# A change to a kernel

A Trainium2 kernel in raw Bass. Each change is traced through the code before it is run; then its result is given, and at the end why.

## The inputs

From the reference program:

~~~python
D_MODEL = 2048
BATCH = 1
SEQ = 256
DEPTH = 2
N_EVEN = (DEPTH + 1) // 2
N_ODD = DEPTH // 2
Q_BLOCK = 128
EPS = 1e-6
NEG_INF = -1e30
NSA_HEADS = 8
NSA_KV_HEADS = 2
NSA_GROUP = NSA_HEADS // NSA_KV_HEADS
NSA_HEAD_DIM = 128
CMP_LEN = 32
CMP_STRIDE = 16
CMP_HIDDEN = 256
SLC_LEN = 64
SLC_TOPN = 16
WINDOW = 512
MLA_HEADS = 8
MLA_Q_RANK = 512
MLA_KV_RANK = 512
MLA_NOPE = 128
MLA_ROPE = 64
MLA_V = 128
ROPE_THETA = 10000.0
FOX_HEADS = 16
FOX_HEAD_DIM = D_MODEL // FOX_HEADS
REL_BUCKETS = 32
REL_MAX_DIST = 4096
FFN_HIDDEN = ((8 * D_MODEL + 2) // 3 + 255) // 256 * 256
EVEN_SPLITS = (NSA_HEADS * NSA_HEAD_DIM, 3 * 2 * NSA_KV_HEADS * NSA_HEAD_DIM, 3 * NSA_HEADS,
               MLA_Q_RANK, MLA_KV_RANK, MLA_ROPE)
EVEN_IN = sum(EVEN_SPLITS)
EVEN_MIX = NSA_HEADS * NSA_HEAD_DIM + MLA_HEADS * MLA_V
FOX_SPLITS = (D_MODEL, D_MODEL, D_MODEL, FOX_HEADS, D_MODEL)
FOX_IN = sum(FOX_SPLITS)
kernel_name = 'hybrid_nsa_mla_fox_trunk'
~~~

The reference program's inputs, by name, type and shape:

~~~text
x: float32 [1, 256, 2048]
c: float32 [1, 2048]
positions: int32 [1, 256]
rel_bias: float32 [32, 8]
ada_w: float32 [2, 2048, 12288]
ada_b: float32 [2, 12288]
norm_mix: float32 [2, 2048]
norm_ffn: float32 [2, 2048]
ffn_w1: float32 [2, 2048, 5632]
ffn_w3: float32 [2, 2048, 5632]
ffn_w2: float32 [2, 5632, 2048]
even_w_in: float32 [1, 2048, 3672]
even_w_out: float32 [1, 2048, 2048]
nsa_gate_b: float32 [1, 24]
nsa_cmp_pos_k: float32 [1, 32, 128]
nsa_cmp_w1_k: float32 [1, 4096, 256]
nsa_cmp_w2_k: float32 [1, 256, 128]
nsa_cmp_pos_v: float32 [1, 32, 128]
nsa_cmp_w1_v: float32 [1, 4096, 256]
nsa_cmp_w2_v: float32 [1, 256, 128]
mla_q_norm: float32 [1, 512]
mla_w_uq: float32 [1, 512, 1536]
mla_kv_norm: float32 [1, 512]
mla_w_ukv: float32 [1, 512, 2048]
fox_w_in: float32 [1, 2048, 8208]
fox_w_out: float32 [1, 2048, 2048]
fox_f_b: float32 [1, 16]
fox_q_norm: float32 [1, 128]
fox_k_norm: float32 [1, 128]
final_norm: float32 [2048]
~~~

## The kernel

This version passes the check below. Parts that the changes do not touch are left out, as marked.

~~~python
from contextlib import ExitStack
import numpy as np
import concourse.bass as bass
import concourse.mybir as mybir
F32, F32R, BF16, I32 = mybir.dt.float32, mybir.dt.float32r, mybir.dt.bfloat16, mybir.dt.int32
ALU, ACT, AX = mybir.AluOpType, mybir.ActivationFunctionType, mybir.AxisListType
P, T, D, FF = 128, 256, 2048, 5632
KT = D // P
EPS, NEG = 1e-6, -1e30
# ... lines 10 to 15 stand in the diff
ADA_ORDER = [((layer, seg), kt) for layer, seg, a, b in (
    (0, G1, 0, 16), (0, SC2, 0, 16), (0, SH2, 0, 16), (0, G2, 0, 16),
    (1, SH1, 0, 8), (1, SC1, 0, 16), (1, SH1, 8, 16), (1, SC2, 0, 16), (1, G1, 0, 16), (1, SH2, 0, 16), (1, G2, 0, 16))
    for kt in range(a, b)]
ADA_DONE = {vec: n + 1 for n, (vec, kt) in enumerate(ADA_ORDER) if kt == KT - 1}
ADA_APART = (1, SH1)
ADA_BEFORE = dict(zip([v for v in ADA_DONE if v != ADA_APART][1:], [v for v in ADA_DONE if v != ADA_APART]))
# ... lines 23 to 73 left out
        self.name, self.i, self.units, self.buf, self.before = name, i, units, buf, before
# ... lines 75 to 79 left out
    def tick(self, ins, key, by=1):
# ... lines 81 to 88 left out
class Plan:
# ... lines 90 to 93 left out
    def unit(self, kind, **kw):
        u = Unit(kind, self.s, {"w": self.w, "a": self.a, "r": self.r}[kind], self.w, self.a, self.r, **kw)
        self.s += 1
        self.w += kind == "w"
        self.a += kind == "a"
        self.r += kind == "r"
        self.kinds.append(kind)
        return u
    def chunk(self, name, i, weights, ada=0, buf=None, early=()):
        units, done = [], 0
        for j, (src, nk, cols, kt0) in enumerate(weights):
            units.append(early[j] if j < len(early) else self.unit("w", src=src, nk=nk, cols=cols, kt0=kt0))
            while done < ada * (j + 1) // len(weights):
                units.append(self.unit("a"))
# ... lines 108 to 112 left out
class Up:
    def __init__(self, plan, layer, part, first, n, ada):
        self.vec = ADA_ORDER[plan.a][0] if ada else None
        assert not ada or ADA_ORDER[plan.a][1] == 0
        self.layer, self.first, self.n, self.ada = layer, first, n, ada
        self.key = ("up", layer, part)
        self.peel = int(part == 0)
        self.na = 4 if ada else 0
        self.s0, self.w0, self.a0, self.before = plan.s, plan.w, plan.a, list(plan.last)
        self.first_units = []
        self.pattern = []
        for j in range(8):
            self.pattern.append(("w", j))
            if ada and j >= 4:
                self.pattern.append(("a", j - 4))
        assert len(self.pattern) % RING == 0
        assert plan.kinds[-RING:] == ["w"] * RING
        for i in range(n):
            for kind, j in self.pattern:
                u = plan.unit(kind, nk=4, cols=512)
                if i == 0 and kind == "w" and j < 2:
                    self.first_units.append(u)
        plan.last = [self.key + ("gate",), self.key + ("up",), None]
    def at(self, kind, j):
        return self.pattern.index((kind, j))
class Machine:
    def __init__(self, nc, t, ctx, known):
        self.nc, self.known, self.signals = nc, known, {}
        self.ctx = ctx
        def sb(name, shape, dt=F32):
            return ctx.enter_context(nc.sbuf_tensor(name, shape, dt))
        def overlay(*groups):
            size, made = 0, []
            for group in groups:
                with ExitStack() as one:
                    made.append([one.enter_context(nc.sbuf_tensor(n, s, d)) for n, s, d in group])
# ... lines 149 to 158 left out
        ((self.AHI, self.ALO), (_, self.XG), (self.O, self.KN, self.RP, self.KRO, self.HCT, self.KCT, self.VCN)) = overlay(
            [("AHI", [P, KT, T], F32R), ("ALO", [P, KT, T], F32R)],
            [("XG_ROOM", [P, KT, T], F32), ("XG", [P, KT, T], F32)],
            [("O", [P, 16, T], F32), ("KN", [P, 8, T], F32), ("RP", [P, 2, 8, 64], F32), ("KRO", [P, 2, P], F32),
             ("HCT", [P, 2, 2, 30], F32), ("KCT", [P, 32], F32), ("VCN", [P, 2, P], F32)])
        (self.GHI, self.GLO), (self.PRO,), (self.XT, self.CQH, self.CQL), (_, self.QN), (self.KT_F, self.V_F) = overlay(
            [("GHI", [P, KT, T], F32R), ("GLO", [P, KT, T], F32R)],
# ... lines 166 to 190 left out
        self.COND = sb("COND", [P, KT])
        self.GS = sb("GS", [P, 4, KT])
        self.SHM = sb("SHM", [P, 4, KT])
        self.MD = sb("MD", [P, KT])
# ... lines 195 to 229 left out
        self.PS = ctx.enter_context(nc.psum_tensor("PS", [P, 8, 512], F32))
        self.ID, self.UT, self.ONE = (self.CON[:, c:c + P] for c in (C_ID, C_UT, C_ONE))
# ... lines 232 to 245 left out
    def half(self, bank=7):
        return self.PS[:, bank, :].rearrange("p (j t) -> p j t", t=T)
    def eo_half(self, e):
        return self.half(2 if e < 2 else 7)
    def acc(self, buf):
# ... lines 251 to 261 left out
    def make_plan(self, t):
        plan = self.plan = Plan()
        def rows(w, cols, n, per=4, tiles=KT):
# ... lines 265 to 269 left out
        def scale_unit(g, i):
            self.scales.append(plan.unit("r", vec=(0, SC1), kt=4 * i, kt0=512 * g))
            self.prologue += [self.scales[-1], ("shift", g, i)]
        def weight_unit(c, g):
            src, nk, cols, kt0 = rows(win, 512 * c, 512)[g]
            opening[c].append(plan.unit("w", src=src, nk=nk, cols=cols, kt0=kt0))
            self.prologue.append(opening[c][-1])
# ... lines 277 to 280 left out
            scale_unit(g, 1)
            scale_unit(g, 2)
            weight_unit(0, g)
            weight_unit(1, g)
            scale_unit(g, 3)
        weight_unit(2, 3)
        self.even_in = [plan.chunk("even_in", i, rows(win, 512 * i, 512), buf=i, early=opening[i]) for i in range(3)]
# ... lines 288 to 302 stand in the diff
            self.out_order += [early[n % 2][-1]] + self.out_ada[-1]
        self.even_out = [plan.chunk("out0", i, rows(wout, 512 * i, 512), (0, 0, 5, 0)[i], early=early[i] if i < 2 else ()) for i in range(4)]
        def ffn(layer, ada_up, ada_down):
            parts = []
            for k, (first, n) in enumerate(((0, 4), (4, 4), (8, 3))):
                up = Up(plan, layer, k, first, n, ada_up[k])
                down = []
                for i in range(4):
                    ws = [(t["ffn_w2"][layer][512 * (first + c):512 * (first + c + 1), 512 * i:512 * i + 512]
                           .rearrange("(k p) n -> p k n", p=P), 4, 512, 4 * ((c + 1) % n)) for c in range(n)]
                    down.append(plan.chunk(f"down{layer}{k}", i, ws, ada_down[k][i]))
                parts.append((up, down))
# ... lines 315 to 318 left out
        self.fox_at = {kp: s for s, kp in enumerate(self.fox_kind)}
        first = [[], []]
        for g in range(4):
            for s in range(2):
                src, nk, cols, kt0 = rows(fin, D * s, 512)[g]
                first[s].append(plan.unit("w", src=src, nk=nk, cols=cols, kt0=kt0))
        self.fox_in = []
        for s, (kind, part) in enumerate(self.fox_kind):
            weights = rows(fin, 3 * D, 16, per=KT) if kind == "f" else rows(fin, D * "qkv".index(kind) + 512 * part, 512)
            self.fox_in.append(plan.chunk("fox", s, weights, 1, buf=2 if kind == "f" else s % 2 if s < 2 else (s + 1) % 2, early=first[s] if s < 2 else ()))
        self.fox_first = sorted(self.fox_in[0].w + self.fox_in[1].w, key=lambda u: u.s)
        self.fox_g = [plan.chunk("fox_g", i, rows(fin, 3 * D + 16 + 512 * i, 512), (3, 2, 3, 2)[i], buf=i % 2) for i in range(4)]
        self.fox_out = [plan.chunk("out1", i, rows(fout, 512 * i, 512), (3, 3, 3, 0)[i], buf=i % 2) for i in range(4)]
        during = {("fox", 4): 0, ("fox", 5): 1, ("fox", 7): 2, ("fox", 8): 3, ("fox", 10): 4, ("fox", 11): 5, ("fox_g", 0): 6, ("fox_g", 1): 7}
        self.pair_in = {key: 12 + p for key, p in during.items()}
        self.ffns.append(ffn(1, (True, False, False), (none, none, none)))
        assert plan.a == len(ADA_ORDER) and plan.r == KT + 8
# ... lines 336 to 339 left out
        self.in_rows = {k: v for k, v in self.finish_at.items() if v[1] not in (G1, G2)}
        self.ahead = {1: self.ffns[0][0][0].first_units, 2: self.fox_first[:2], 3: self.ffns[1][0][0].first_units}
        self.first_unit = {units[0].n for units in self.ahead.values()}
# ... lines 343 to 351 left out
        for layer in range(2):
            order += [("norm", 2 * layer + 1, g) for g in range(4)]
            for k in range(3):
                order += [("up", layer, k), ("up", layer, k, "last")]
            if layer == 0:
                order += [("norm", 2, g) for g in range(4)] + [("fox", s) for s, (kind, _) in enumerate(self.fox_kind) if kind in "qk"]
                order += [("fox_g", i) for i in range(4)]
        self.before_batch = dict(zip(order[1:], order[:-1]))
    def buffer_used(self, u):
        return u.n - (3 if u.n - 1 in self.first_unit else 2 if u.n - 2 in self.first_unit or u.n in self.swapped else 1)
    def freed_by(self, key):
# ... lines 363 to 366 left out
            return ("silu_done", key) if key[-1] == "gate" else ("st_ready", key[:3] + ("last",))
        if name == "mla":
            return ("heads_kept", key)
        if name == "fox":
            return ({"q": "st_ready", "k": "st_ready", "v": "heads_kept", "f": "fz_ready"}[self.fox_kind[i][0]], key)
        if name == "fox_g":
            return ("og_ready", key)
# ... lines 374 to 381 stand in the diff
        if key[0] == "norm":
            return ("tf_ready", key + (None,))
        if key in (("even_in", 5), ("even_in", 6)):
            return ("tf_ready", key)
        if key[0] in ("eo", "up", "fox_g"):
            return ("lo_split", key)
        if key == ("cmp", 1):
# ... lines 389 to 398 left out
def sync_program(block, nc, t, out, m):
    @block.sync
    def _(sp):
        kinds = m.plan.kinds
        def load(u):
            if u.s >= RING:
                if kinds[u.s - RING] == "r":
                    sp.wait_ge(m["row_used"].sem, u.r_before - sum(k == "r" for k in kinds[u.s - RING + 1:u.s]))
                elif kinds[u.s - RING] == "w":
                    sp.wait_ge(m["lo_ready"].sem, u.w_before - sum(k == "w" for k in kinds[u.s - RING + 1:u.s]))
                else:
                    sp.wait_ge(m["ada_used"].sem, u.a_before - sum(k == "a" for k in kinds[u.s - RING + 1:u.s]))
            slot, full = u.s % RING, m.raw_full[u.s % RING]
            if u.src is None:
                (layer, seg), kt = u.vec, u.kt
                if u.kind == "r":
                    at = D * seg + u.kt0
                    src = t["ada_w"][layer][P * kt:P * kt + 512, at:at + 512].rearrange("(k p) n -> p k n", p=P)
                    sp.dma_start(m.RAW[:, slot, :].rearrange("p (k n) -> p k n", n=512), src).then_inc(full, 16)
                    return
                sp.dma_start(m.RAW[:, slot, :], t["ada_w"][layer][P * kt:P * kt + P, D * seg:D * seg + D]).then_inc(full, 16)
                return
            dst = m.w_view(m.RAW, u).rearrange("p (k n) -> p k n", n=u.cols)
            if isinstance(u.src, tuple):
                sp.dma_start(dst[:, :, 0:24], u.src[0]).then_inc(full, 16)
                m[f"kr_full{slot}"].tick(sp.dma_start(dst[:, :, 24:88], u.src[1]), u.kt0, 16)
            else:
                sp.dma_start(dst, u.src).then_inc(full, 16)
        def load_chunks(chunks):
            for c in chunks:
                for u in c.units:
                    load(u)
        def load_up(up):
            w1, w3 = t["ffn_w1"][up.layer], t["ffn_w3"][up.layer]
            layer, seg = up.vec or (0, 0)
            def turn(i, first):
                for j, (kind, n) in enumerate(up.pattern):
# ... lines 436 to 442 left out
                        sp.wait_ge(m["ada_used"].sem, i * 4 + (up.a0 + k + 1 - 4 * ago))
                    slot = (up.s0 + j) % RING
                    if kind == "a":
                        at = slice(P * n, P * n + P) if first else bass.ds(i * (4 * P) + P * n, P)
                        sp.dma_start(m.RAW[:, slot, :], t["ada_w"][layer][at, D * seg:D * seg + D]).then_inc(m.raw_full[slot], 16)
# ... lines 448 to 462 left out
        def wait(name, key):
            sp.wait_ge(m[name].sem, m[name].at(key))
        m["vec_full"].tick(sp.dma_start(m.VC[:], t["vectors"][:, :]), 0, 16)
        for n, u in enumerate(m.prologue):
            if isinstance(u, tuple):
                load_shift(*u[1:])
            else:
# ... lines 470 to 478 stand in the diff
                    m["w2c_full"].tick(sp.dma_start(m.W2C[:, i], t[name][0].rearrange("(k p) n -> p k n", p=P)), "all", 16)
        load_chunks(m.mla_in)
        for u in m.out_order:
            load(u)
        load_chunks(m.even_out[2:])
        for up, down in m.ffns[0]:
            load_up(up)
            load_chunks(down)
        for u in sorted(m.fox_in[0].units + m.fox_in[1].units, key=lambda u: u.s):
            load(u)
# ... lines 489 to 493 left out
        for tb in range(2):
            for half, name in enumerate(("result", "result_act")):
                cols = slice(1024 * half, 1024 * half + 1024)
# ... lines 497 to 499 left out
def gpsimd_program(block, nc, t, out, m):
    @block.gpsimd
    def _(pool):
        def wait(name, key):
            pool.wait_ge(m[name].sem, m[name].at(key))
        last_use = [("bias_kept", 5), ("y_added", ("out0", 3)), ("y_added", ("down02", 3)), ("y_added", ("out1", 3))]
        for k, (layer, seg) in enumerate(GATES):
            wait(*last_use[k])
            for q in range(4):
                row = t["ada_b"][layer:layer + 1, D * seg + 512 * q:D * seg + 512 * q + 512]
# ... lines 510 to 520 left out
def scalar_program(block, nc, t, out, m):
    @block.scalar
    def _(act):
        A = nc.scalar.activation
        def wait(name, key):
            act.wait_ge(m[name].sem, m[name].at(key))
# ... lines 527 to 547 left out
        def run(chunks, first=lambda c: None, second=lambda c: None, then=(), between=lambda c, j: None, last=None):
            for i, c in enumerate(chunks):
# ... lines 550 to 552 left out
                if c.key in m.in_rows:
                    vrows_kept(m.in_rows[c.key])
# ... lines 555 to 634 left out
        m["silu_done"].tick(A(m.COND[:], m.VC[:, V_C:V_C + KT], ACT.Silu), "cond")
# ... lines 636 to 655 left out
        def even_first(c):
# ... lines 657 to 661 left out
            if c.i < 5:
                wait(*(("bias_sum", 5) if c.i < 2 else ("t_done", ("even_in", 0 if c.i == 2 else c.i - 1))))
                m["st_copied"].tick(A(m.S2[:] if c.i == 1 else m.ST[:], m.acc(c.buf), ACT.Copy), c.key)
                if c.i >= 3:
                    m["nv_ready"].tick(A(m.NV[:, c.i - 3], m.acc(c.buf)[:, :, 256:512], ACT.Copy), c.key)
            else:
                squares(c.key, lambda tb: m.acc(c.buf)[:, tb, :], lambda tb: m.S2[:, tb, :])
# ... lines 669 to 701 left out
        act.wait_ge(m["row_used"].sem, m.cmp_in[1][-1].n + 1)
        m["st_copied"].tick(A(m.ST[:, :, 0:256], m.PS[:, 0, :].rearrange("p (i n) -> p i n", i=2), ACT.Copy), ("cmp", 1))
        def mla_evict(i):
# ... lines 705 to 707 left out
            heads = m.acc(c.buf)[:, :, 0:c.w[0].cols].rearrange("p b (h n) -> p b h n", h=2)
# ... lines 709 to 711 left out
        def mla_keep(i):
            wait("t_done", ("mla", i))
            dst, h = (m.QN, 2 * i) if i < 4 else (m.KN, 2 * (i - 4))
            m["qk_kept"].tick(A(dst[:, h:h + 2, :], m.half(), ACT.Copy), ("mla", i))
# ... lines 716 to 795 left out
        def ffn(parts, key, then, come, norm_in):
            for k, (up, down) in enumerate(parts):
# ... lines 798 to 807 left out
                def hidden(i, first):
                    if first:
# ... lines 810 to 820 left out
                        A(m.S2[:], m.acc(0), ACT.Silu).then_inc(silu.sem, 1)
# ... lines 822 to 830 left out
                    A(m.S2[:], m.acc(0), ACT.Silu).then_inc(silu.sem, 1)
# ... lines 832 to 844 left out
                for c in down:
                    prep(c, (0, 1))
                    if c.key in m.in_rows:
                        vrows_kept(m.in_rows[c.key])
# ... lines 849 to 863 left out
        def fox_first(c):
# ... lines 865 to 867 left out
            if c.key[0] == "fox_g":
                if c.i:
                    wait("st_ready", ("fox_g", c.i - 1))
                m["og_ready"].tick(A(m.S2[:], m.acc(c.buf), ACT.Sigmoid), c.key)
                return
            kind, part = m.fox_kind[c.i]
            if kind == "v":
                m["heads_kept"].tick(A(m.V_F[:, part], m.acc(c.buf), ACT.Copy), c.key)
# ... lines 876 to 883 left out
        def fox_squares(c):
# ... lines 885 to 889 left out
            m["sq_ready"].tick(A(m.S2[:], m.acc(c.buf), ACT.Square), c.key)
# ... lines 891 to 931 left out
def tensor_program(block, nc, t, out, m):
    @block.tensor
    def _(pe):
        mm, turn = nc.tensor.matmul, nc.tensor.transpose
        def wait(name, key):
            pe.wait_ge(m[name].sem, m[name].at(key))
# ... lines 938 to 964 left out
        def unit(c, j, stat, ready, rows=(0, 1)):
            u = c.w[j]
            if j == 0 and c.before:
                wait(*m.freed_by(c.before))
            if ready:
                wait(*ready)
            pe.wait_ge(m["lo_ready"].sem, u.n + 1)
            if c.key in (("even_in", 7), ("fox", m.fox_at["f", 0])):
                turned_product(u, stat, m.acc(c.buf)[0:u.cols, 0, 0:T], j == 0, j == len(c.w) - 1).then_inc(m["w_used"].sem, 1)
                return
            ins = product(u.n, u.nk, u.cols, stat, lambda tb: m.acc(c.buf)[0:P if len(rows) == 2 else 30, tb, 0:u.cols],
                          j == 0, j == len(c.w) - 1, rows)
            ins.then_inc(m["w_used"].sem, 1)
        def finish(v, blocks=range(KT)):
            if v in GATES:
                vector_rows(v)
# ... lines 981 to 989 stand in the diff
                wait("t_read", ("fox", m.fox_at["k", 3]))
            pe.wait_ge(m["ada_used"].sem, ADA_DONE[v])
            for q in range(4):
                ins = mm(m.PS[32 * q:32 * q + 32, 6, :], m.ONE[:, 0:32], m.adder(v)[:, 512 * q:512 * q + 512], start=True, stop=True)
            m["ada_sum"].tick(ins, (v, 3))
        def vector_columns(v):
            wait("vrows_kept", v)
            for c in range(4):
                at = m.PS[:, 6, 0:KT].rearrange("p (q c) -> p q c", c=4)[:, :, c]
# ... lines 999 to 1013 left out
        def staged(key, starts, k=0, tile=None):
            tile = m.ST if tile is None else tile
            batch(key, [(m.tps(k)[:, j, P * tb:P * tb + P], tile[:, tb, s:s + P], P)
                        for j, s in enumerate(starts) for tb in range(2)], k)
# ... lines 1018 to 1027 left out
        def rows_turn(c, n, tb):
            wait("y_added", m.rows_key(c, tb))
            if tb == 0:
                wait("xg_kept", ("norm", n, 1))
                if c.key in m.finish_at:
                    wait("sum_read", m.finish_at[c.key])
# ... lines 1034 to 1037 left out
        def spread(n, tb):
# ... lines 1039 to 1041 left out
            m["spread_done"].tick(mm(m.PS[:, 4 + tb, 0:P], m.ONE, m.DG[:, tb, :], start=True, stop=True), (n, tb))
        def last_two(c, stat, ready):
            n, count = m.norm_of[c.key[0]], len(c.w)
            for tb in range(2):
                for j in (count - 2, count - 1):
# ... lines 1047 to 1051 left out
                    ins = product(u.n + (j == count - 1), u.nk, u.cols, stat(u), lambda tb: m.acc(c.buf)[:, tb, :], False, j == count - 1, (tb,),
                                  (lambda: spread(n, 0)) if tb and j == count - 1 and n != "final" else None, 1, apart=j == count - 2)
                    if tb:
                        ins.then_inc(m["w_used"].sem, 1)
                        if j == count - 2 and n != "final":
                            rows_turn(c, n, 0)
                    elif j == count - 1:
                        m["half_done"].tick(ins, c.key)
        def first_unit(c, n, u_n, dst, beside=None):
            whi, wlo = (w[:].rearrange("p (k n) -> p k n", n=512) for w in (m.WSH, m.WSL))
            for tb in range(2):
# ... lines 1063 to 1068 left out
                if tb == 0:
                    rows_turn(c, n, 1)
                    if n == 2:
                        finish((1, SC2), range(0, 8))
                        spread(n, 1)
                        finish((1, SC2), range(8, KT))
# ... lines 1075 to 1077 left out
        def opening_unit(c, j):
# ... lines 1079 to 1083 left out
            for k in range(4):
                kt = u.kt0 + k
                wait("lo_split", ("norm", 0, kt))
                for tb in range(2):
                    xh, xl = (a[:, kt, P * tb:P * tb + P] for a in (m.AHI, m.ALO))
                    dst = m.acc(c.buf)[:, tb, :]
                    mm(dst, xh, whi[:, k, :], start=kt == 0, stop=False)
                    mm(dst, xh, wlo[:, k, :], start=False, stop=False)
                    ins = mm(dst, xl, whi[:, k, :], start=False, stop=kt == KT - 1)
            ins.then_inc(m["w_used"].sem, 1)
        def run(chunks, stat, ready, after=lambda c: None, rows=(0, 1), between=lambda c, j: None):
            for i, c in enumerate(chunks):
                if c.key in m.finish_at:
                    if c.i == 3:
                        wait("xg_kept", ("norm", m.norm_of[c.key[0]], 1))
                    (vector_rows if c.key in m.in_rows else finish)(m.finish_at[c.key])
                out = c.key[0] in m.norm_of
                for j, u in enumerate(c.w):
                    if j == 2 and c.key in m.in_rows:
                        vector_columns(m.in_rows[c.key])
# ... lines 1104 to 1107 left out
                    unit(c, j, stat(c, u), ready(c, j), rows)
# ... lines 1109 to 1136 left out
        def spread_both():
            wait("diag_ready", 0)
            m["spread_done"].tick(mm(m.PS[:, 5, 0:T], m.ONE, m.DGF, start=True, stop=True), 0)
        def scale_rows(g, i):
# ... lines 1141 to 1148 left out
            m["row_used"].tick(ins, ("ada", u.n))
            if i == 3:
                m["row_used"].noted["row", g] = m["row_used"].value
        def columns(g):
# ... lines 1153 to 1158 left out
            for j in range(4):
                at = 512 * g + P * j
                ins = mm(m.PS[:, 7, KT + 4 * g + j:KT + 4 * g + j + 1], m.ACC[:, at:at + P], m.ONE[:, 0:1], start=True, stop=True)
# ... lines 1162 to 1194 left out
        def cmp_unit(n):
            i, u = n // 4, m.cmp_in[n // 4][n % 4]
# ... lines 1197 to 1202 left out
        def scores(p):
            name, h0 = m.pairs[p]
            if 2 <= p < 8:
                wait("l_ready", p - 2)
            for j in range(2):
                h = h0 + j
                bank = m.PS[:, m.score_bank(p) + j, :]
                for tb in range(2):
# ... lines 1211 to 1217 left out
                    ins = mm(bank[:, at:at + n], q, k, start=True, stop=not extra)
                    if extra:
                        ins = mm(bank[:, at:at + n], *extra, start=False, stop=True)
# ... lines 1221 to 1229 left out
        def values(p):
            name, h0 = m.pairs[p]
            wait("pt_ready", p)
            if p > 0:
                wait("o_ready", p - 1)
            bank = m.PS[:, m.value_bank(p), :]
            for j in range(2):
                h = h0 + j
                if name == "mla":
                    v = [m.MV[:, s, h, :] for s in range(2)]
                else:
                    g = h // 4
                    v = [m.NV[:, name == "win", s, P * g:P * g + P] for s in range(2)]
                pt = m.PT[:, p % 2, j, :]
                mm(bank[:, 256 * j:256 * j + P], pt[:, 0:P], v[0], start=True, stop=True)
                o = bank[:, 256 * j + P:256 * j + 256]
                mm(o, pt[:, P:2 * P], v[0], start=True, stop=False)
                ins = mm(o, pt[:, 2 * P:3 * P], v[1], start=False, stop=True)
            m["pv_done"].tick(ins, p)
        wait(*m.freed_by(("even_in", 6)))
        scores(0)
        finish((0, G1))
# ... lines 1252 to 1259 left out
        for p in range(8):
            if p < 7:
                scores(p + 1)
            if p:
                values(p - 1)
# ... lines 1265 to 1271 left out
        values(7)
        def mla_unit(i):
# ... lines 1274 to 1277 left out
            unit(c, 0, halves(m.CQH, m.CQL, 0 if i < 4 else 4), ("lo_split", ("even_in", 5 if i < 4 else 6)))
        def mla_turn(i):
# ... lines 1280 to 1282 left out
            for j in range(2):
                for tb in range(2):
                    ins = turn(m.half()[:, j, P * tb:P * tb + P], m.ST[:, tb, P * j:P * j + P], m.ID)
            m["t_done"].tick(ins, ("mla", i))
        def rope_turn(r):
# ... lines 1288 to 1291 left out
            for j in range((2, 2, 1)[r]):
                for tb in range(2):
                    pair = 2 * r + j - 1
                    src = flat(m.RR[:, tb, 2 * pair:2 * pair + 2, :]) if pair >= 0 else m.KRO[:, tb, :]
# ... lines 1296 to 1305 left out
        def cmp_values(half):
            if half:
# ... lines 1308 to 1310 left out
            for n in range(8):
                h, tb = 4 * half + n // 2, n % 2
                ins = mm(m.PS[:, 4 + n // 4, P * (n % 4):P * (n % 4) + P], m.PTC[tb][:, P * h:P * h + P], m.VCN[0:15, half, :], start=True, stop=True)
            m["cmp_pv"].tick(ins, half)
# ... lines 1315 to 1340 left out
        mla_turn(2)
        cmp_turn(1)
        mla_unit(4)
        mla_turn(3)
        cmp_values(0)
        mla_unit(5)
        mla_turn(4)
# ... lines 1348 to 1354 stand in the diff
        rope_turn(1)
        def eo_turn(e):
            if e == 0:
                wait("heads_kept", ("mla", 6))
            elif e == 2:
                wait("qk_kept", ("mla", 7))
            else:
                wait("lo_split", ("eo", e - 1))
            wait(*(("o_ready", 4 + e) if e >= 4 else ("cmp_o", e // 2)))
            for j in range(2):
# ... lines 1365 to 1371 stand in the diff
            wait("lo_split", ("eo", 2 * j + half))
            pe.wait_ge(m["lo_ready"].sem, u.n + 1)
            whi, wlo = (w[:, u.n % 2, :].rearrange("p (k n) -> p k n", n=512) for w in (m.WHI, m.WLO))
            for k in (2 * half, 2 * half + 1):
                for tb in range(2):
                    xh, xl = (a[:, u.kt0 + k, P * tb:P * tb + P] for a in (m.GHI, m.GLO))
                    dst = m.acc(c.buf)[:, tb, :]
# ... lines 1379 to 1388 stand in the diff
        rope_turn(2)
# ... lines 1390 to 1395 stand in the diff
        wait("heads_kept", ("mla", 7))
        wait("qk_kept", ("rope", 2))
        values(8)
        scores(9)
        out_unit(1, 0, 0)
        eo_turn(3)
        out_unit(1, 0, 1)
        turn_p(9)
        out_unit(0, 1, 0)
        values(9)
        scores(10)
        out_unit(0, 1, 1)
        eo_turn(4)
        out_unit(1, 1, 0)
        eo_turn(5)
        out_unit(1, 1, 1)
        turn_p(10)
        out_unit(0, 2, 0)
        values(10)
        scores(11)
        out_unit(0, 2, 1)
# ... lines 1417 to 1424 stand in the diff
        out_unit(0, 3, 1)
        out_unit(1, 3, 1)
        x_turn(1, 0)
        run(m.even_out[2:], lambda c, u: halves(m.GHI, m.GLO, u.kt0), lambda c, j: ("lo_split", ("eo", 7)))
        def ffn(parts, come, n_norm):
            for k, (up, down) in enumerate(parts):
                st, td = m["st_ready"], m["t_done"]
                s0, st0, lo0 = m["silu_done"].at(up.key + ("base",)), st.at(up.key) - up.peel, m["lo_split"].at(up.key) - up.peel
                if up.key in m.finish_at:
                    finish(m.finish_at[up.key])
# ... lines 1435 to 1437 left out
                def hidden(i, first):
                    for j in range(8):
# ... lines 1440 to 1445 left out
                        if first and j == 0:
                            def beside(tb):
                                wait("y_read", m.rows_key(come, tb))
                                pe.wait_ge(m["lo_ready"].sem, up.w0 + 2)
                                return product(up.w0 + 1, 4, 512, halves(m.AHI, m.ALO, 0), lambda tb: m.acc(1)[:, tb, :], True, False, (tb,),
                                               None if tb else lambda: spread(n_norm, 1))
                            pe.wait_ge(m["lo_ready"].sem, up.w0 + 1)
                            first_unit(come, n_norm, up.w0, lambda tb: m.acc(0)[:, tb, :], beside)
# ... lines 1454 to 1460 left out
                        product(up.w0 + j, 4, 512, halves(m.AHI, m.ALO, 4 * g), lambda tb: m.acc(buf)[:, tb, :],
# ... lines 1462 to 1477 left out
                for c in down:
                    if c.key in m.finish_at:
                        if c.i == 3:
                            wait("xg_kept", ("norm", n_next, 1))
                        (vector_rows if c.key in m.in_rows else finish)(m.finish_at[c.key])
                    for j, u in enumerate(c.w):
                        if j == 2 and c.key in m.in_rows:
                            vector_columns(m.in_rows[c.key])
# ... lines 1486 to 1493 left out
                        unit(c, j, halves(m.GHI, m.GLO, u.kt0), None)
# ... lines 1495 to 1499 left out
        def fox_scores(p):
# ... lines 1501 to 1503 left out
            for j in range(2):
                h = m.pairs[p][1] + j
                bank = m.PS[:, 4 + j, :]
                for tb in range(2):
                    qs, n, at = slice(P * tb, P * tb + P), P + P * tb, P * tb
                    mm(bank[:, at:at + n], m.QT_F[:, h, qs], m.KT_F[:, h, 0:n], start=True, stop=False)
                    mm(bank[:, at:at + n], m.HEADB[0:96, h:h + 1].to_broadcast([96, P]), m.CUMB[:, 0:n], start=False, stop=False)
                    ins = mm(bank[:, at + n - P:at + n], m.IDB[:], m.NEGB[:], start=False, stop=True)
# ... lines 1512 to 1529 left out
        def cumulate():
            wait("ls_kept", 0)
            mm(m.PS[:, 4, 0:16], m.UT, m.Z[:, 3, 0, :], start=True, stop=True)
            mm(m.PS[:, 4, 16:32], m.ONE, m.Z[:, 3, 0, :], start=True, stop=False)
# ... lines 1534 to 1565 left out
        def fox_opening():
            q, k, f = m.fox_in[:3]
            for j, u in enumerate(m.fox_first):
# ... lines 1569 to 1573 left out
                if j == 1:
                    wait("sum_read", (1, SC2))
                pe.wait_ge(m["lo_ready"].sem, u.n + 1)
                if j == 0:
                    first_unit(m.ffns[0][2][1][3], 2, u.n, lambda tb: m.acc(0)[:, tb, :])
                    continue
                product(u.n, 4, 512, halves(m.AHI, m.ALO, u.kt0), lambda tb: m.acc(c.buf)[:, tb, :], g == 0, g == 3).then_inc(m["w_used"].sem, 1)
            unit(f, 0, halves(m.AHI, m.ALO, 0), None)
# ... lines 1582 to 1585 left out
def vector_program(block, nc, t, out, m):
    @block.vector
    def _(dve):
        V = nc.vector
        TS, TT, STT = V.tensor_scalar, V.tensor_tensor, V.scalar_tensor_tensor
        def wait(name, key):
            dve.wait_ge(m[name].sem, m[name].at(key))
# ... lines 1593 to 1605 left out
        def ada(u):
            v, kt, acc = u.vec, u.kt, m.adder(u.vec)
            dve.wait_ge(m.raw_full[u.s % RING], 16 * (u.s // RING + 1))
            raw = m.RAW[:, u.s % RING, :]
            if kt == 0:
                if v in ADA_BEFORE:
                    wait("ada_sum", (ADA_BEFORE[v], 3))
                TS(acc[:], raw, m.COND[:, 0:1], None, ALU.mult).then_inc(m["ada_used"].sem, 1)
            else:
                dve.wait_ge(m["ada_used"].sem, u.n)
                STT(out=acc[:], in0=raw, scalar=m.COND[:, kt:kt + 1], in1=acc[:], op0=ALU.mult, op1=ALU.add).then_inc(m["ada_used"].sem, 1)
        def finish(v):
            layer, seg = v
            n = 2 * layer + (seg >= SH2)
            if v in GATES:
                wait("grow_bias", GATES.index(v))
                wait("ada_sum", (v, 3))
# ... lines 1623 to 1629 stand in the diff
                m["sum_read"].tick(TT(m.SHM[:, n, :], total, bias, ALU.add), (layer, seg))
                dve.wait_ge(m["sum_read"].sem, m["sum_read"].value)
                m["sh_ready"].tick(V.tensor_copy(m.MARK, m.SHM[:, n, 0:1]), n)
                dve.wait_ge(m["sh_ready"].sem, m["sh_ready"].value)
            else:
                gain = m.VC[:, (V_MIX if seg == SC1 else V_FFN) + KT * layer:][:, 0:KT]
                m["sum_read"].tick(TT(m.MD[:], total, bias, ALU.add), (layer, seg))
                dve.wait_ge(m["sum_read"].sem, m["sum_read"].value)
                m["gs_ready"].tick(STT(out=m.GS[:, n, :], in0=m.MD[:], scalar=1.0, in1=gain, op0=ALU.add, op1=ALU.mult), n)
                dve.wait_ge(m["gs_ready"].sem, m["gs_ready"].value)
        def chunk_done(c):
            dve.wait_ge(m["w_used"].sem, c.w[-1].n + 1)
        def run(chunks, first=lambda c: None, second=lambda c: None, then=(), between=lambda c, j: None, last=None, before=None):
            for i, c in enumerate(chunks):
                seen = 0
                for u in c.units:
                    if u.kind == "a":
                        ada(u)
# ... lines 1648 to 1655 left out
                    if seen == (4 if c.key in m.in_rows else 1) and c.key in m.finish_at:
                        finish(m.finish_at[c.key])
# ... lines 1658 to 1692 left out
        def shift(g, i):
            n = 4 * g + i
            dve.wait_ge(m.pro_full[n % RING], 16 * (n // RING + 1))
            acc = m.ACC[:, 512 * g:512 * g + 512]
            for k in range(4):
                kt = 4 * i + k
                src, by = m.PRO[:, n % RING, 512 * k:512 * k + 512], m.COND[:, kt:kt + 1]
                if kt == 0:
                    ins = TS(acc, src, by, None, ALU.mult)
                else:
                    dve.wait_ge(m["shift_step"].sem, m["shift_step"].value)
                    ins = STT(out=acc, in0=src, scalar=by, in1=acc, op0=ALU.mult, op1=ALU.add)
# ... lines 1705 to 1712 left out
        for a, (src, rest) in enumerate(((m.DL, m.DL2), (m.DL2, m.DL3), (m.DL3, None))):
# ... lines 1714 to 1750 left out
        def opened(g):
            wait("columns", g)
            at = slice(4 * g, 4 * g + 4)
            bias = m.VC[:, V_ADA:V_ADA + 6 * KT].rearrange("p (s k) -> p s k", k=KT)[:, :, at]
            TT(m.SHM[:, 0, at], m.PS[:, 7, KT + 4 * g:KT + 4 * g + 4], bias[:, SH1], ALU.add)
# ... lines 1756 to 1806 left out
        def even_first(c):
            if c.i == 7:
                chunk_done(c)
                m["gk_kept"].tick(V.tensor_copy(m.GK, m.acc(c.buf)[0:88, 0, 0:T]), c.key)
            elif c.i >= 5:
                inverse_root(c.key, 2, 512)
                wait("t_done", m.before_batch[c.key])
                for tb in range(2):
                    m["st_ready"].tick(TS(m.ST[:, tb, :], m.acc(c.buf)[:, tb, :], m.RS[:, 3, tb:tb + 1], None, ALU.mult), c.key)
# ... lines 1816 to 1821 left out
        def blocks():
            link(V.memset(m.BF[:, :, :, 30:32], 0.0))
            for i in range(2):
                at = (V_PK, V_PV)[i]
                for g in range(2):
                    for half in range(2):
                        l0 = 16 * half
# ... lines 1829 to 1862 left out
        def logits(p):
# ... lines 1864 to 1868 left out
            bank = m.score_bank(p)
            src, dst = m.PS[:, bank:bank + 2, 0:384], m.L[:, b]
# ... lines 1871 to 1882 left out
            m["l_ready"].tick(ins, p)
            dve.wait_ge(m["l_ready"].sem, m["l_ready"].value)
# ... lines 1885 to 1887 left out
        def outputs(p):
            name, h0 = m.pairs[p]
            b = p % 2
            wait("exp_done", p)
            link(V.reciprocal(m.RC[:, b, :], m.SM[:, b, :]))
            ps = m.PS[:, m.value_bank(p), :]
            if name in ("sel", "win"):
                gate = m.GATES[:].rearrange("p b (h c) -> p h b c", c=3)[:, h0:h0 + 2, :, 1 + (name == "win")]
                rc = m.RC[:, b, :].rearrange("p (h b) -> p h b", h=2)
                wait("gates_ready", 0)
                link(TT(rc, rc, gate, ALU.mult))
                wait("pv_done", p)
                for j in range(4):
                    o, by = m.O[:, h0 + j // 2, P * (j % 2):P * (j % 2) + P], m.RC[:, b, j:j + 1]
                    if name == "sel":
                        ins = TS(o, ps[:, P * j:P * j + P], by, None, ALU.mult)
                    else:
                        ins = STT(out=o, in0=ps[:, P * j:P * j + P], scalar=by, in1=o, op0=ALU.mult, op1=ALU.add)
                    m["o_ready"].tick(ins, p)
            else:
                wait("pv_done", p)
                dst = m.QT_F[:, h0:h0 + 2, :] if name == "fox" else m.O[:, 8 + h0:10 + h0, :]
                m["o_ready"].tick(TT(dst.rearrange("p h (b d) -> p (h b) d", b=2), ps.rearrange("p (a d) -> p a d", a=4),
                                     m.RC[:, b, :].unsqueeze(2).to_broadcast([P, 4, P]), ALU.mult), p)
        finish((0, G1))
        logits(0)
        latent_low(m.even_in[6])
        wait("gk_turned", 0)
        gk = m.PS[:, 4, 0:T].rearrange("p (b n) -> p b n", b=2)
        V.tensor_copy(m.KRR[:], gk[:, :, 24:88])
        m["gates_in"].tick(TT(m.GATES[:], gk[:, :, 0:24], m.GB[:].unsqueeze(1).to_broadcast([P, 2, 24]), ALU.add), ("even_in", 7))
# ... lines 1919 to 1925 stand in the diff
        dve.wait_ge(m["row_used"].sem, m.cmp_in[1][-1].n + 1)
        lo(mla[0])
        outputs(7)
        lc = m.L[:, 0, 0, 0:240]
        lc3, lc4 = lc.rearrange("p (a n) -> p a n", n=15), lc.rearrange("p (b h n) -> p b h n", b=2, h=8)
        bc = m.S2[:, 0, 0:240]
        bc4 = bc.rearrange("p (b h n) -> p b h n", b=2, h=8)
# ... lines 1933 to 1936 left out
        for u in mla_ada[0]:
            ada(u)
# ... lines 1939 to 1942 left out
        for u in mla_ada[1]:
            ada(u)
# ... lines 1945 to 1953 left out
        for u in mla_ada[2]:
            ada(u)
# ... lines 1956 to 1963 left out
        def cmp_add(half):
            wait("cmp_pv", half)
            o = flat(m.O[:, 4 * half:4 * half + 4, :])
            m["cmp_o"].tick(TT(o, m.PS[:, 4:6, :].rearrange("p a b -> p (a b)"), o, ALU.add), half)
        def rotate():
# ... lines 1969 to 1973 left out
            for src, dst, tm, cs, sn in ((m.KRR[:], m.KRO[:, :, 0:64], tmp3, m.COS[:], m.SIN[:]), (m.RP[:], m.RR, tmp, c4, s4)):
                i1, i2 = ((slice(None),) * (len(src.shape) - 1) + (s,) for s in (slice(0, 32), slice(32, 64)))
# ... lines 1976 to 1983 left out
        for u in mla_ada[3]:
            ada(u)
        lo(mla[4])
        for u in mla_ada[4]:
            ada(u)
        lo(mla[5])
        cmp_add(0)
        rotate()
        lo(mla[6])
        cmp_add(1)
# ... lines 1994 to 2034 stand in the diff
                wait("y_added", ("out0", 0))
            wait("gate_full", GATE_OF[c.key[0]])
            cols = slice(512 * c.i, 512 * c.i + 512)
            y = m.TF[:].rearrange("p (b j) t -> p b (j t)", b=2)
            m["y_read"].tick(TT(y, m.acc(c.buf), m.GROW[:, cols].unsqueeze(1).to_broadcast([P, 2, 512]), ALU.mult), c.key)
            dve.wait_ge(m["y_read"].sem, m["y_read"].value)
            m["y_added"].tick(TT(m.X[:, :, cols], m.X[:, :, cols], y, ALU.add), c.key)
        def residual_rows(c, tb):
# ... lines 2043 to 2048 left out
            m["y_read"].tick(TT(y, m.acc(c.buf)[:, tb, :], m.GROW[:, 1536:2048], ALU.mult), m.rows_key(c, tb))
# ... lines 2050 to 2089 left out
        def enter(c, n, prep):
# ... lines 2091 to 2105 left out
            if n == 2:
                finish((1, SC2))
# ... lines 2108 to 2114 left out
        def ffn(parts, then, come, norm_in):
            for k, (up, down) in enumerate(parts):
                following = (parts[k + 1][0].first_units[0],) if k < 2 else then
                s0, t0, h0 = m["silu_done"].at(up.key + ("base",)), m["t_done"].at(up.key) - up.peel, m["hi_split"].at(up.key) - up.peel
                if up.key in m.finish_at:
                    finish(m.finish_at[up.key])
                def clear(up):
                    if up.ada:
# ... lines 2123 to 2129 left out
                def hidden(i, first):
                    for s, (kind, j) in list(enumerate(up.pattern))[1:] + [(per, ("w", 8))]:
# ... lines 2132 to 2136 left out
                            dve.wait_ge(m["ada_used"].sem, i * 4 + (up.a0 + j))
                            col = slice(j, j + 1) if first else bass.ds(i * 4 + j, 1)
                            STT(out=m.ACC[:], in0=m.RAW[:, slot, :], scalar=m.COND[:, col], in1=m.ACC[:],
                                op0=ALU.mult, op1=ALU.add).then_inc(m["ada_used"].sem, 1)
# ... lines 2141 to 2151 left out
                        if j == 1:
# ... lines 2153 to 2155 left out
                            TT(m.ST[:], m.S2[:], m.acc(1), ALU.mult).then_inc(m["st_ready"].sem, 1)
# ... lines 2157 to 2170 left out
                def last_hidden(c):
# ... lines 2172 to 2174 left out
                    m["st_ready"].tick(TT(m.ST[:], m.S2[:], m.acc(1), ALU.mult), up.key + ("last",))
# ... lines 2176 to 2178 left out
                for c in down:
                    seen = 0
                    for u in c.units:
                        if u.kind == "a":
                            ada(u)
# ... lines 2184 to 2188 left out
                        if seen == 1 and c.key in m.finish_at and c.key not in m.in_rows:
                            finish(m.finish_at[c.key])
# ... lines 2191 to 2198 left out
                        if seen == 3 and c.key in m.in_rows:
                            finish(m.finish_at[c.key])
# ... lines 2201 to 2231 left out
        def head_rows(c):
            from_root(c.key, 8)
            wait("t_done", m.before_batch[c.key])
            src = m.acc(c.buf).rearrange("p b (h d) -> p (b h) d", h=4)
            m["st_ready"].tick(TT(flat(m.ST[:]).rearrange("p (a d) -> p a d", a=8), src, m.RS[:, 3, :].unsqueeze(2).to_broadcast([P, 8, P]), ALU.mult), c.key)
        def forget_in(c):
            chunk_done(c)
            link(TS(m.FZ, m.acc(c.buf)[0:16, 0, 0:T], m.FB[0:16, 0:1], None, ALU.add))
# ... lines 2240 to 2252 left out
        def fox_between(c, j):
# ... lines 2254 to 2256 left out
            if c is fox_chunks[0] and j == 1:
                fox_second(m.fox_in[0])
                ada(m.fox_in[2].units[-1])
# ... lines 2260 to 2279 left out
            if j == 0 and c is not fox_chunks[0]:
                before = fox_chunks[fox_chunks.index(c) - 1].key
                if before in m.pair_in:
                    outputs(m.pair_in[before])
# ... lines 2284 to 2293 left out
        ada(m.fox_in[0].units[-1])
        lo(m.fox_in[2].w[0])
        fox_first(m.fox_in[0])
        ada(m.fox_in[1].units[-1])
# ... lines 2298 to 2313 left out
        for engine in (sync_program, gpsimd_program, scalar_program, tensor_program, vector_program):
# ... lines 2315 to 2318 left out
def declare(nc, arrays):
    t = {n: nc.dram_tensor("in_" + n, a.shape, mybir.dt.from_np(a.dtype), kind="ExternalInput").ap() for n, a in arrays.items()}
# ... lines 2321 to 2332 left out
~~~

## The check

Each version is built for the chip and then run in the instruction-level simulator with its race detector on. The run must end, and the outputs must be finite and agree with the reference within bounds. A version can fail by a data race, a semaphore race, a deadlock, NaN or inf, wrong values, a read of memory that it has not written, or a refusal by the build. The simulator fills memory that was never written with NaN and refuses most reads of bytes that still belong to an earlier tile.

## Change 1, to the kernel above

~~~diff
--- before.py
+++ after.py
@@ -10,6 +10,7 @@
 RING = 4
 SH1, SC1, G1, SH2, SC2, G2 = range(6)
 GATES = ((0, G1), (0, G2), (1, G1), (1, G2))
+PAIRS_WITH_ADA = (0, 2, 3, 5, 6)
 GATE_OF = {"out0": 0, "down00": 1, "down01": 1, "down02": 1, "out1": 2, "down10": 3, "down11": 3, "down12": 3}
 N_CMP, CMP_LEN, CMP_STRIDE = 15, 32, 16
 NSA_SCALE, MLA_SCALE, FOX_SCALE = 128 ** -0.5, 192 ** -0.5, 128 ** -0.5
@@ -288,15 +289,17 @@
         self.even_in += [plan.chunk("even_in", i, rows(win, 512 * i + (24 if i > 4 else 0), 512), 4, buf=(i + 1) % 2) for i in range(3, 7)]
         self.even_in.append(plan.chunk("even_in", 7, [
             (tuple(win[:, a:b].rearrange("(k p) n -> p k n", p=P) for a, b in ((2560, 2584), (3608, 3672))), KT, 88, 0)], buf=0))
-        self.cmp_in, self.nsa_ada = [[], []], []
+        self.cmp_in, self.nsa_ada = [[], []], {}
         for i, n in enumerate(("nsa_cmp_w1_k", "nsa_cmp_w1_v")):
             for src, nk, cols, kt0 in rows(t[n][0], 0, 256, per=8, tiles=32):
                 self.cmp_in[i].append(plan.unit("r", src=src, nk=nk, cols=cols, kt0=kt0))
-                self.nsa_ada.append(plan.unit("a"))
+                pair = len(self.cmp_in[0]) + len(self.cmp_in[1]) - 1
+                if pair in PAIRS_WITH_ADA:
+                    self.nsa_ada[pair] = plan.unit("a")
         self.mla_in = ([plan.chunk("mla", i, rows(t["mla_w_uq"][0], 384 * i, 384, tiles=4), 1, buf=(i + 1) % 2) for i in range(4)]
                        + [plan.chunk("mla", 4 + i, rows(t["mla_w_ukv"][0], 512 * i, 512, tiles=4), (2, 2, 1, 1)[i], buf=(i + 1) % 2) for i in range(4)])
         early, self.out_ada, self.out_order = [[], []], [], []
-        for n, count in enumerate((0, 1, 1, 1, 2, 1, 1, 2)):
+        for n, count in enumerate((1, 1, 2, 2, 2, 2, 1, 1)):
             src, nk, cols, kt0 = rows(wout, 512 * (n % 2), 512)[n // 2]
             early[n % 2].append(plan.unit("w", src=src, nk=nk, cols=cols, kt0=kt0))
             self.out_ada.append([plan.unit("a") for _ in range(count)])
@@ -374,8 +377,8 @@
         if name == "cmp":
             return ("st_copied", key)
         return ("y_read", key)
-    def sum_bank(self, v):
-        return 5 if v == (0, SC2) else 2 if v == (1, SC2) else 6
+    def sum_room(self, v):
+        return self.PS[:, 5, 384:512] if v == (0, SC2) else self.PS[:, 2 if v == (1, SC2) else 6, 0:256]
     def staged_by(self, key):
         return "st_copied" if key in [("even_in", i) for i in range(5)] else "st_ready"
     def t_freed_by(self, key):
@@ -470,9 +473,10 @@
                 load(u)
         load_chunks(m.even_in[3:])
         cmp_units = m.cmp_in[0] + m.cmp_in[1]
-        for n, (u, a) in enumerate(zip(cmp_units, m.nsa_ada)):
+        for n, u in enumerate(cmp_units):
             load(u)
-            load(a)
+            if n in m.nsa_ada:
+                load(m.nsa_ada[n])
             if n == 1:
                 wait("ss_ready", ("even_in", 6))
                 for i, name in enumerate(("nsa_cmp_w2_k", "nsa_cmp_w2_v")):
@@ -981,9 +985,10 @@
                 return
             pe.wait_ge(m["ada_used"].sem, ADA_DONE[v])
             acc = m.adder(v)
-            bank = m.sum_bank(v)
+            room = m.sum_room(v)
+            n = min(P, room.shape[1] - KT)
             for j in blocks:
-                ins = mm(m.PS[:, bank, j:j + P], acc[:, P * j:P * j + P], m.ONE, start=True, stop=True)
+                ins = mm(room[:, j:j + n], acc[:, P * j:P * j + P], m.ONE[:, 0:n], start=True, stop=True)
             m["ada_sum"].tick(ins, (v, 3))
         def vector_rows(v):
             if v == (1, G1):
@@ -1348,7 +1353,6 @@
         cmp_values(1)
         mla_unit(6)
         wait("cmp_o", 1)
-        finish((0, SC2))
         mla_turn(5)
         rope_turn(0)
         mla_unit(7)
@@ -1365,7 +1369,7 @@
                 for tb in range(2):
                     ins = turn(m.eo_half(e)[:, j, P * tb:P * tb + P], m.O[:, 2 * e + j, P * tb:P * tb + P], m.ID)
             m["t_done"].tick(ins, ("eo", e))
-        def out_unit(i, j, half):
+        def out_unit(i, j, half, within=lambda: None):
             c, u = m.even_out[i], m.even_out[i].w[j]
             if j == half == 0:
                 wait(*m.freed_by(c.before))
@@ -1379,10 +1383,11 @@
                     mm(dst, xh, whi[:, k, :], start=j == k == 0, stop=False)
                     mm(dst, xh, wlo[:, k, :], start=False, stop=False)
                     ins = mm(dst, xl, whi[:, k, :], start=False, stop=j == k == 3)
+                if k % 2 == 0:
+                    within()
             if half:
                 ins.then_inc(m["w_used"].sem, 1)
         eo_turn(0)
-        wait("sum_read", (0, SC2))
         wait("qk_kept", ("rope", 0))
         scores(8)
         mla_turn(6)
@@ -1390,6 +1395,7 @@
         eo_turn(1)
         mla_turn(7)
         out_unit(0, 0, 0)
+        finish((0, SC2))
         turn_p(8)
         eo_turn(2)
         out_unit(0, 0, 1)
@@ -1417,8 +1423,7 @@
         eo_turn(6)
         out_unit(1, 2, 0)
         turn_p(11)
-        out_unit(1, 2, 1)
-        values(11)
+        out_unit(1, 2, 1, lambda: values(11))
         out_unit(0, 3, 0)
         eo_turn(7)
         out_unit(1, 3, 0)
@@ -1623,7 +1628,7 @@
                 m["gate_summed"].tick(TT(m.GSUM, m.PS[:, 6, :], m.GSUM, ALU.add), GATES.index(v))
                 return
             wait(*(("columns_done", v) if v in m.in_rows.values() else ("ada_sum", (v, 3))))
-            modulate(layer, seg, n, m.PS[:, m.sum_bank(v), 0:KT])
+            modulate(layer, seg, n, m.PS[:, 6, 0:KT] if v in m.in_rows.values() else m.sum_room(v)[:, 0:KT])
         def modulate(layer, seg, n, total):
             bias = m.VC[:, V_ADA + 96 * layer + KT * seg:V_ADA + 96 * layer + KT * seg + KT]
             if seg in (SH1, SH2):
@@ -1919,7 +1924,8 @@
         for p in range(8):
             if p:
                 logits(p)
-            ada(m.nsa_ada[p])
+            if p in m.nsa_ada:
+                ada(m.nsa_ada[p])
             if p:
                 outputs(p - 1)
         mla, mla_ada = [c.w[0] for c in m.mla_in], [[u for u in c.units if u.kind == "a"] for c in m.mla_in]
@@ -1994,41 +2000,46 @@
         for u in mla_ada[5]:
             ada(u)
         lo(mla[7])
-        finish((0, SC2))
         for u in mla_ada[6] + mla_ada[7]:
             ada(u)
+        out_ada = m.out_ada
         lo(c0[0])
         eo_low(0)
+        ada(out_ada[0][0])
         logits(8)
         eo_low(1)
         lo(c1[0])
+        finish((0, SC2))
         eo_low(2)
-        ada(m.out_ada[1][0])
+        ada(out_ada[1][0])
         outputs(8)
         logits(9)
         lo(c0[1])
         eo_low(3)
-        ada(m.out_ada[2][0])
+        ada(out_ada[2][0])
         lo(c1[1])
-        ada(m.out_ada[3][0])
+        ada(out_ada[2][1])
         outputs(9)
         logits(10)
+        ada(out_ada[3][0])
         eo_low(4)
         lo(c0[2])
-        ada(m.out_ada[4][0])
+        ada(out_ada[3][1])
         eo_low(5)
+        ada(out_ada[4][0])
         lo(c1[2])
-        ada(m.out_ada[4][1])
+        ada(out_ada[4][1])
         outputs(10)
         logits(11)
+        ada(out_ada[5][0])
         lo(c0[3])
         eo_low(6)
-        ada(m.out_ada[5][0])
+        outputs(11)
+        ada(out_ada[5][1])
         lo(c1[3])
-        outputs(11)
+        ada(out_ada[6][0])
         eo_low(7)
-        for u in m.out_ada[6] + m.out_ada[7]:
-            ada(u)
+        ada(out_ada[7][0])
         def residual(c):
             chunk_done(c)
             if c.key == ("out0", 1):
~~~

### Trace

1. The hunks, in order.
- `PAIRS_WITH_ADA = (0, 2, 3, 5, 6)`: a new constant.
- Plan: `nsa_ada` becomes a dict with 5 "a" units in place of 8; `out_ada` counts become (1,1,2,2,2,2,1,1). Touches unit numbers, RAW slots, `ada_used` values.
- `sum_room`: (0,SC2) goes to `PS[:, 5, 384:512]`; others to columns 0:256 of bank 2 or 6.
- Sync: loads `nsa_ada[n]` only where it exists.
- Tensor `finish`: matmul width `n`.
- Tensor: `finish((0, SC2))` moves from after `wait("cmp_o", 1)` to after `out_unit(0, 0, 0)`; `wait("sum_read", (0, SC2))` before `scores(8)` is removed.
- `out_unit` gains `within`; `values(11)` moves inside `out_unit(1, 2, 1)`.
- Vector `finish`: reads `sum_room(v)[:, 0:KT]`.
- Vector: `ada` in the pair loop is conditional; `finish((0, SC2))`, the `ada` calls and `outputs(11)` move.

2. Count of "a" units. Old: 8 + (0+1+1+1+2+1+1+2) = 17. New: 5 + (1+1+2+2+2+2+1+1) = 17. The assert `plan.a == len(ADA_ORDER)` holds. `pair` runs 0..7: the first K unit gives 1+0−1 = 0, the last V unit 4+4−1 = 7, the same index as `n` in `cmp_units` and `p` on the vector side.

3. Which vector each unit carries. `even_in` 3..6 take a = 0..15, (0,G1). New `nsa_ada` takes 16..20. The mla chunks take 21, 22, 23, 24, then 25–26, 27–28, 29, 30. `out_ada[0][0]` is 31, the last (0,SC2) tile, so `ADA_DONE[(0,SC2)]` = 32 is reached there. `out_ada[1][0]` is 32, kt 0 of (0,SH2), which waits `("ada_sum", ((0,SC2), 3))`. The last unit is 31+11 = 42, as before (34+8). Every vector `ada` call is listed once and in rising order.

4. Can the `finish((0,SC2))` handshake close a cycle? Tensor waits `ada_used` ≥ 32 after `out_unit(0,0,0)`. Vector issues `ada(out_ada[0][0])` after `lo(c0[0])` and `eo_low(0)`; `eo_low(0)` needs `eo_turn(0)`, issued earlier on tensor. Vector's `finish` comes after `logits(8)`, `eo_low(1)`, `lo(c1[0])`; tensor issues `scores(8)` and `eo_turn(1)` before its `finish`. The load order is w(c0[0]), a31, w(c1[0]), a32, w(c0[1]), a33, a34; with RING = 4, w(c0[1]) needs the slot of w(c0[0]), freed by `lo(c0[0])`. The bodies of `lo` and `eo_low` are left out. No cycle forms in the printed lines.

5. Shapes in `finish`. For (0,SC2): room width 128, `n = min(128, 128−16)` = 112. j = 0 writes bank 5 columns 384:496, j = 15 writes 399:511, inside the bank. Each later matmul overwrites from column j up, so room column j keeps block j's sum. Other vectors: width 256, n = 128, j = 15 ends at 143, as before. `m.ONE[:, 0:n]` is an SBUF slice, a legal moving operand. The vector read of columns 384:400 follows `wait("ada_sum", (v, 3))`.

6. Bank 5 is now shared in time with the scores. `logits` reads `PS[:, bank:bank+2, 0:384]`; `score_bank` is left out, though the removed `sum_read` wait before `scores(8)` and the new offset 384 fit banks 4 and 5. Tensor's `finish` is released by `ada_used` ≥ 32, incremented by `ada(out_ada[0][0])`; the next vector step is `logits(8)`. No printed line orders the 16 matmuls against `logits(8)`. The Trainium skill, "PSUM — Partial Sum Buffer", states that two engines on one bank and quadrant collide even at disjoint columns. An order may come through `out_unit(0,0,0)`, which waits `("lo_split", ("eo", 0))` and `lo_ready`, both from steps before `logits(8)` on vector; those give none. Calls between `mla_turn(6)` and `eo_turn(1)` are left out. This is a possible bank conflict, dependent on the unseen bank number. The byte ranges 0:384 and 384:511 are disjoint. `start=True` clears only bits, and the score groups are closed by then.

7. The hook in `out_unit`. The loop is `for k in (2 * half, 2 * half + 1)`; with half = 1, k is 2 and 3, and `if k % 2 == 0: within()` fires once, after k = 2. So `values(11)` is issued once, between k = 2 and k = 3. Its `start=True` matmuls go to `value_bank(11)`; that function is left out, and the open group is in `acc(c.buf)`. `values(9)` and `values(10)` already sit between halves of open groups, but on chunk 0 after half 0; the bank relation for chunk 1 cannot be formed.

8. Waits of the moved `values(11)`: `("pt_ready", 11)` and `("o_ready", 10)`. `turn_p(11)` is issued before it, and `outputs(10)` precedes `logits(11)` on vector. The `w_used` increment of unit (1,2) now comes after `pt_ready` 11. Does vector wait on that increment before `logits(11)`? `lo(c0[3])` comes after `logits(11)`, so the scores chain is free. `pt_ready` comes from lines left out. `lo(c0[3])` writes weight buffer `u.n % 2`, last used by unit (0,2), finished earlier. `lo(c1[3])` needs unit (1,2) done, and follows `outputs(11)`, which waits `("pv_done", 11)`, issued inside that unit. No cycle arises.

9. `outputs(11)` after `eo_low(6)`. It writes `O[:, 8+h0:10+h0]`, heads 14:16 for the last pair; `eo_turn(7)` reads them after `("o_ready", 11)`. `eo_low(6)` needs `eo_turn(6)`, issued before `out_unit(1,2,0)`. That closes by the wait in `eo_turn`.

10. Reuse of the room. Vector's `modulate` reads bank 5 columns 384:400 before `outputs(8)`. Tensor's `scores(9)` writes score columns only up to 384, and follows `values(8)`. `values(8)` waits `("pt_ready", 8)` and `("o_ready", 7)`; neither comes after vector's `finish` in the printed lines. If `score_bank(9)` covers bank 5, this is a second same-bank overlap of disjoint bytes. `wait("l_ready", p − 2)` applies only for p < 8. Earlier readers of columns 384:512: `cmp_add(1)` reads banks 4:6, and tensor keeps `wait("cmp_o", 1)` before the new `finish`.

11. RAW slots in the NSA part. The plan order is r0, a16, r1, r2, a17, r3, a18, r4, r5, a19, r6, a20, r7. `load` picks its wait from `kinds[u.s − RING]`, so r2's successor a17 waits for r0's `row_used`, and r4 (s+7) waits for r2. a19 waits for r3, a20 for r4, each consumed by `cmp_unit` in left-out lines. The sync order equals the plan order.

12. Weighing. Counts, shapes and printed wait chains close. What stays open is bank 5: the moved matmuls and the removed `sum_read` wait leave tensor writes and vector reads near each other in one bank, on disjoint columns, with the bank number unseen. No byte range is shared without order in the printed lines. The riskiest new access is the write to `PS[:, 5, 384:511]`; earlier readers are closed by `wait("cmp_o", 1)`, its reader by `wait("ada_sum", (v, 3))`. The forecast is a pass, with a bank conflict reported as a data race the likeliest failure.

Verdict before the run: it passes the check (chance of passing: 57 in 100).

### Result

The version failed with a data race.

~~~text
PsumBankConflict: PSUM bank conflict (core 0): PE WRITE(PS) and the earlier DVE READ(PS) both use PSUM bank 5, partitions 0-31, and nothing orders them: the earlier instruction is DVE instruction #389 and engine PE is only synchronized with DVE instructions through #386.
Prior Instruction I-13650 : DVE TensorScalarPtr out=[dt.float32@L_set+256:[[1536, 128], [384, 2], [1, 128]]] in=[dt.float32@PS_set+2304:[[4096, 128], [512, 2], [1, 128]], 0.07216878364870322, dt.float32@CON_set+384:[[646, 128], [0, 2], [1, 128]]] op0=AluOpType.mult reverse0=False op1=AluOpType.add reverse1=False apply_transpose=False is_tensor_scalar_addr=False is_scalar_tensor_tensor=True is_tensor_tensor_scan=False negate_second_output=False  update:S[l_ready]++1
Current Instruction I-5293 :  PE Matmult wait:S[ada_used]>=32 out=[dt.float32@PS_set+2944:[[4096, 128], [1, 112]]] in=[dt.float32@CON_set+256:[[646, 128], [1, 112]], dt.float32@ACC_set:[[2048, 128], [1, 128]]] start_tensor_calc=True stop_tensor_calc=True tile_size=(128, 128) tile_position=(0, 0) 
~~~

## Trying a fix

Steps 6 and 10 found it: DVE #389 is a `logits(8)` read at `PS_set+2304`, banks 4 and 5; PE writes `+2944`, bank 5, ordered only through #386. PE must await `l_ready` 8, then `sum_read` before `turn_p(8)`, likely in those banks; `finish` moves up beside `logits(8)`.

~~~diff
--- before.py
+++ after.py
@@ -1396,5 +1396,7 @@
         mla_turn(7)
         out_unit(0, 0, 0)
+        wait("l_ready", 8)
         finish((0, SC2))
+        wait("sum_read", (0, SC2))
         turn_p(8)
         eo_turn(2)
@@ -2008,7 +2010,7 @@
         ada(out_ada[0][0])
         logits(8)
+        finish((0, SC2))
         eo_low(1)
         lo(c1[0])
-        finish((0, SC2))
         eo_low(2)
         ada(out_ada[1][0])
~~~

The first wait orders the score reads before the column sums, and the second orders the vector read of bank 5 before later writes there. `logits(8)` needs only `scores(8)`, issued earlier, and the moved `finish` needs nothing behind it. The risk is a deadlock, if a left-out wait before `out_unit(0, 0, 0)` ends depends on `eo_low(1)`, or another bank conflict around `values(11)`. A pass is likelier than either. Chance of passing: 77 in 100.

The patched version passed the check.

The pass confirms that `wait("l_ready", 8)` cures the reported conflict; the patched version was not run on a chip. Neither the `sum_read` wait nor the moved `finish` was tested alone. The banks of `turn_p(8)` are a guess; if neither they nor `value_bank(8)`, which is left out, is bank 5, the `sum_read` wait could stand before `scores(9)`. Of the two steps that the try names, only step 6 found the reported pair; step 10 suspected another one. Given up: TensorE and VectorE wait here for each other. "needs only `scores(8)`" is unproven: lines 1864 to 1868 are left out.

## Why change 1 failed

The deciding rule is from the Trainium skill, "PSUM — Partial Sum Buffer": two engines on one bank and quadrant collide even at disjoint columns. On a chip an overlap raises `PSUM_COLLISION` and the reader mostly gets wrong data (not run).

In the original kernel `finish((0, SC2))` came before `scores(8)`, guarded by `wait("sum_read", (0, SC2))`, so the sums were written and read before the score products.

The trace in hindsight. Step 6 found the pair and cited the bank rule. Step 12 kept bank 5 as the likeliest failure but still forecast a pass, leaning on a sentence that is true and does not settle a bank conflict: "No byte range is shared without order in the printed lines". It closed the new write with `wait("cmp_o", 1)` and `wait("ada_sum", (v, 3))`, which order the earlier `cmp_add(1)` and the later `modulate`, not `logits(8)`. It gave weight to disjoint columns, which the rule that step 6 had cited does not accept as protection.

The printed code pointed to bank 5 for the scores. The old `sum_bank` gave 5 and needed `wait("sum_read", (0, SC2))` ahead of `scores(8)`, and the new room starts at 384, where the `0:384` of `logits` ends.

Step 10's second suspicion was not reported by a run; in the patched version the `sum_read` wait puts `modulate`'s read before `scores(9)`.

Step 6 was also false in "Calls between `mla_turn(6)` and `eo_turn(1)` are left out": the one call there, `rope_turn(2)`, is printed. Step 7 left chunk 1 open without need: its group runs from `start=j == k == 0` in `out_unit(1, 0, 0)` to `stop=j == k == 3` in `out_unit(1, 3, 1)`, so `values(9)`, `values(10)` and `values(11)` already sat inside it in the original kernel. The count 32 in step 3 and the columns in step 5 hold.

To carry over. When a change places a matmul output in spare columns of a PSUM bank in which another engine reads or writes the same quadrant, find the semaphore waits, direct or through a chain, that order the matmul against each such access, before and after. Disjoint columns in one bank and quadrant do not close the question.
